# A change to a kernel

A Trainium2 kernel in raw Bass for eight cores. Each change is traced through the code before it is run; then its result is given, and at the end why.

## The inputs

From the reference program:

~~~python
D_MODEL = 1024
BATCH = 8
SEQ = 2048
DEPTH = 1
CHUNK = 64
D_RNN = D_MODEL // 2
RNN_BLOCKS = 8
RNN_BLOCK_W = D_RNN // RNN_BLOCKS
RNN_CONV_W = 4
RG_C = 8.0
ATT_HEAD_DIM = 64
D_ATT = D_MODEL // 2
N_ATT_HEADS = D_ATT // ATT_HEAD_DIM
LOOKBACK = 8
BAND = (LOOKBACK + 1) * CHUNK
REL_CLIP = 128
D_MIX = D_RNN + D_ATT
D_IN = 2 * D_RNN + 3 * D_ATT
D_FF = 2816
FFN_CONV_W = 3
EPS = 1e-6
ADA_SCALE = 0.5
NEG_INF = -1e30
kernel_name = "hybrid_rglru_chunkattn_convffn_adaln"
def setup_inputs(seed: int = 0) -> dict:
    key = jax.random.key(seed)
    ks = jax.random.split(key, 24)
    f32 = jnp.float32
    nrm = lambda k, shape, s: jax.random.normal(k, shape, f32) * s
    u = jax.random.uniform(ks[12], (DEPTH, D_RNN), f32, 0.9, 0.999)
    return {
        "x": nrm(ks[0], (BATCH, SEQ, D_MODEL), 1.0),
        "c": nrm(ks[1], (BATCH, D_MODEL), 1.0),
        "ada_w": nrm(ks[2], (DEPTH, D_MODEL, 6 * D_MODEL), ADA_SCALE * D_MODEL ** -0.5),
        "ada_b": nrm(ks[3], (DEPTH, 6 * D_MODEL), 0.02),
        "norm1_g": 1.0 + nrm(ks[4], (DEPTH, D_MODEL), 0.02),
        "w_in": nrm(ks[5], (DEPTH, D_MODEL, D_IN), D_MODEL ** -0.5),
        "rnn_conv_w": nrm(ks[6], (DEPTH, RNN_CONV_W, D_RNN), RNN_CONV_W ** -0.5),
        "rnn_conv_b": nrm(ks[7], (DEPTH, D_RNN), 0.02),
        "rg_wa": nrm(ks[8], (DEPTH, RNN_BLOCKS, RNN_BLOCK_W, RNN_BLOCK_W), RNN_BLOCK_W ** -0.5),
        "rg_ba": nrm(ks[9], (DEPTH, D_RNN), 0.02),
        "rg_wx": nrm(ks[10], (DEPTH, RNN_BLOCKS, RNN_BLOCK_W, RNN_BLOCK_W), RNN_BLOCK_W ** -0.5),
        "rg_bx": nrm(ks[11], (DEPTH, D_RNN), 0.02),
        "rg_lambda": jnp.log(u) - jnp.log1p(-u),
        "rel_bias": nrm(ks[13], (DEPTH, N_ATT_HEADS, 2 * REL_CLIP + 1), 0.5),
        "w_out": nrm(ks[14], (DEPTH, D_MIX, D_MODEL), D_MIX ** -0.5),
        "norm2_g": 1.0 + nrm(ks[15], (DEPTH, D_MODEL), 0.02),
        "w_up": nrm(ks[16], (DEPTH, D_MODEL, 2 * D_FF), D_MODEL ** -0.5),
        "ffn_conv_w": nrm(ks[17], (DEPTH, FFN_CONV_W, 2 * D_FF), FFN_CONV_W ** -0.5),
        "ffn_conv_b": nrm(ks[18], (DEPTH, 2 * D_FF), 0.02),
        "w_down": nrm(ks[19], (DEPTH, D_FF, D_MODEL), D_FF ** -0.5),
        "final_g": 1.0 + nrm(ks[20], (D_MODEL,), 0.02),
    }
~~~

## The kernel

This version passes the check below. Parts that the changes do not touch are left out, as marked.

~~~python
import contextlib
import numpy as np
import concourse.bass as bass
import concourse.mybir as mybir
from concourse.bass_utils import run_bass_kernel_spmd
F32 = mybir.dt.float32
BF16 = mybir.dt.bfloat16
ALU = mybir.AluOpType
AF = mybir.ActivationFunctionType
S = 2048
D = 1024
NCORE = 8
# ... lines 13 to 20 stand in the diff
TR = {0: (0, 1), 1: (0, 3), 2: (0, 5), 3: (0, 7), 4: (0, 7), 5: (2, 7), 6: (4, 7), 7: (6, 7)}
INP = [(p, mc, t) for p in (0, 1) for t in range(4) for mc in range(4)]
# ... lines 23 to 58 left out
ATT = att_steps()
N_ATT = len(ATT)
def build_program():
    nc = bass.Bass("TRN2", target_bir_lowering=False)
    def din(name, shape):
        return nc.dram_tensor(name, list(shape), F32, kind="ExternalInput").ap()
    xT = din("xT", [D, S])
# ... lines 66 to 76 left out
    rba = din("rba", [128, 4])
    rbx = din("rbx", [128, 4])
    rlam = din("rlam", [128, 4])
# ... lines 80 to 95 stand in the diff
        if at is None:
            at = off[0]
            off[0] += (nbytes + 31) // 32 * 32
            assert off[0] <= SB_END, (name, off[0])
        return nc.alloc_sbuf_tensor_at(name, list(shape), dt, offset=at)
    prm = alloc("prm", [128, 576], F32)
    pc = [0]
    def pslot(n):
        pc[0] += n
        assert pc[0] <= 576
        return prm[:, pc[0] - n:pc[0]]
    p_c, p_adab, p_mod = pslot(8), pslot(48), pslot(48)
    p_n1g, p_n2g, p_nfg = pslot(8), pslot(8), pslot(8)
# ... lines 109 to 119 stand in the diff
    Etab = alloc("Etab", [128, 8, 640], BF16)
    STAGE0 = off[0]
    xfull = alloc("xfull", [128, 8, 2048], F32)
    xrp = alloc("xrp", [128, 4, 2056], BF16, at=STAGE0)
    gg = alloc("gg", [128, 4, 2048], BF16, at=STAGE0 + 16448)
# ... lines 125 to 132 stand in the diff
    t_acc = alloc("t_acc", [128, 1024], F32)
    t_xcb = [alloc("t_xcb%d" % i, [128, 1024], BF16) for i in range(2)]
    t_A = [alloc("t_A%d" % i, [128, 1024], F32) for i in range(2)]
    t_B = [alloc("t_B%d" % i, [128, 1024], F32) for i in range(2)]
    t_C = [alloc("t_C%d" % i, [128, 1024], F32) for i in range(2)]
    rstd = alloc("rstd", [128, 2048], F32, at=TMP0)
    sqb = [alloc("sqb%d" % i, [128, 2048], BF16, at=TMP0 + 8192 + 4096 * i) for i in range(2)]
    wring = [alloc("wring%d" % i, [128, 8, 512], BF16) for i in range(3)]
# ... lines 141 to 162 stand in the diff
        return psum[:, i * 512 + c0:i * 512 + c0 + n]
    def banks2(i):
        return psum[:, i * 512:i * 512 + 1024]
    stack = contextlib.ExitStack()
    def sem(name):
        return stack.enter_context(nc.semaphore("s_" + name))
    prm_in, wg_in, tab_in = sem("prm_in"), sem("wg_in"), sem("tab_in")
# ... lines 170 to 193 stand in the diff
    def w_slot(kind, i):
        n = piece_no[kind, i]
        return n % 3, 16 * (n // 3 + 1)
    def w_free(pe_side, n):
        kind, i = NP[n - 3]
# ... lines 199 to 202 left out
    def sp_program(h):
# ... lines 204 to 206 left out
        for kc in range(8):
            h.dma_start(out=xfull[:, kc, :], in_=xT[kc * 128:(kc + 1) * 128, :]).then_inc(x_in[kc], 16)
# ... lines 209 to 242 stand in the diff
            while issued[0] < min(upto, len(NP)):
                n = issued[0]
                if n >= 3:
                    w_free(h, n)
                kind, i = NP[n]
                h.dma_start(out=wring[n % 3][:], in_=piece_src[kind][:, :, i * 512:(i + 1) * 512]).then_inc(w_in_s[n % 3], 16)
# ... lines 249 to 263 left out
        for what, j, k in MIX:
# ... lines 265 to 272 left out
            elif what == "R" and k in (8, 9):
# ... lines 274 to 279 left out
                h.tensor_tensor(g, g, t_B[hf][:], ALU.mult).then_inc(yr, 1)
            elif what == "M" and j + 2 < 12:
# ... lines 282 to 332 stand in the diff
                h.wait_ge(mod_v, i)
            for jj in range(4):
                j = i * 4 + jj
                for kc in range(8):
                    ins = h.matmul(bank(3, 1, j), slot[:, kc, jj * 128:(jj + 1) * 128], c_bf[:, kc:kc + 1], start=kc == 0, stop=kc == 7)
            ins.then_inc(mod_mm, 1)
        for kc in range(8):
            h.wait_ge(sq1, kc + 1)
            for t in range(4):
                ins = h.matmul(bank(4 + t), ones_bf[:], sqb[kc % 2][:, t * 512:(t + 1) * 512], start=kc == 0, stop=kc == 7)
            ins.then_inc(n1_mm, 1)
            if kc % 2 == 1:
# ... lines 345 to 347 left out
                slot, at = w_slot("ada", i)
# ... lines 349 to 369 left out
        for what, j, k in MIX:
# ... lines 371 to 408 left out
        def values(k):
# ... lines 410 to 416 left out
            for e in range(2):
                pr = slice(e * 64, (e + 1) * 64)
                hh = 2 * c + e
                h.matmul(psum[pr, ob * 512 + c0:ob * 512 + c0 + nco], vt[:, g["gkb"], hh * 64:(hh + 1) * 64], pbuf[k % 4][:, e, 0:nco],
                         start=g["first"], stop=g["last"])
            for e in range(2):
                pr = slice(e * 64, (e + 1) * 64)
                ins = h.matmul(psum[pr, db * 512 + c0:db * 512 + c0 + nco], ones_bf[:, 0:64], pbuf[k % 4][:, e, 0:nco],
                               start=g["first"], stop=g["last"])
            ins.then_inc(pv_mm, 1)
        for k in range(N_ATT + LAG):
            if k < N_ATT:
                scores(k)
            if k >= LAG:
# ... lines 431 to 527 stand in the diff
        h.activation(p_cl, p_lam, AF.Exp, scale=-1.0).then_inc(a_pre, 1)
        h.wait_ge(a_pre, 2)
        h.activation(p_cl, p_cl, AF.Ln, bias=1.0).then_inc(a_pre, 1)
        for kc in range(8):
# ... lines 532 to 534 left out
            h.activation(sqb[kc % 2][:], xfull[:, kc, :], AF.Square).then_inc(sq1, 1)
# ... lines 536 to 539 left out
        for hf in range(2):
# ... lines 541 to 566 left out
        for what, j, k in MIX:
            if what == "I":
                in_evict(j)
            elif what == "R" and k in (0, 3):
                hf = k // 3
                c = 2 * j + hf
                c0 = 8 + hf * 1024
# ... lines 574 to 580 stand in the diff
                             scale=p_cw[:, j * 4 + 3:j * 4 + 4]).then_inc(cv_a, 1)
            elif what == "R" and k in (1, 4):
# ... lines 583 to 594 left out
                h.activation(t_A[hf][:], t_A[hf][:], AF.Exp, bias=p_cl[:, j:j + 1], scale=p_cl[:, j:j + 1]).then_inc(rg_a, 1)
            elif what == "R" and k == 6:
                for hf in range(2):
                    h.wait_ge(a2, 2 * j + hf + 1)
                    h.activation(t_B[hf][:], t_B[hf][:], AF.Sqrt, bias=0.25, scale=-0.25).then_inc(rg_sq, 1)
        for k in range(N_ATT):
            nco, sb = ATT[k]["nco"], 4 * (k % 2)
            h.wait_ge(qk_mm, k + 1)
# ... lines 603 to 693 stand in the diff
        h.wait_ge(c_rdy, 1)
        h.tensor_scalar(c_bf[:], p_tmp, 0.5, None, ALU.mult).then_inc(c_rdy, 1)
        h.wait_ge(a_pre, 3)
        h.tensor_scalar(p_cl, p_cl, -4.0, None, ALU.mult).then_inc(gate_rdy, 1)
        h.tensor_scalar(p_ba, p_ba, 0.5, None, ALU.mult).then_inc(gate_rdy, 1)
        h.tensor_scalar(p_bx, p_bx, 0.5, None, ALU.mult).then_inc(gate_rdy, 1)
# ... lines 700 to 708 left out
        for hf in range(2):
# ... lines 710 to 715 left out
        def in_evict(n):
# ... lines 717 to 721 left out
            if p == 0:
                h.tensor_copy(xrp[:, mc, 8 + t * 512:8 + (t + 1) * 512], bank(n % 3)).then_inc(in_v, 1)
            elif p == 2:
                h.tensor_scalar(qs[:, mc, cs], bank(n % 3), 0.125, None, ALU.mult).then_inc(in_v, 1)
            elif p == 3:
                h.tensor_copy(ks[:, mc, cs], bank(n % 3)).then_inc(in_v, 1)
            else:
# ... lines 729 to 742 stand in the diff
                mod_add(j)
            elif k in (0, 3):
                hf = k // 3
                c = 2 * j + hf
# ... lines 747 to 753 stand in the diff
                for kk in range(3):
# ... lines 755 to 757 left out
                    if kk < 2:
                        if kk == 1:
                            h.wait_ge(cv_v, 2 * c + 1)
                        h.scalar_tensor_tensor(t_acc[:], src, wk, t_acc[:], ALU.mult, ALU.add).then_inc(cv_v, 1)
# ... lines 762 to 770 left out
            elif k in (7, 8):
# ... lines 772 to 775 left out
                h.tensor_tensor(t_C[hf][:], t_C[hf][:], t_B[hf][:], ALU.mult).then_inc(rb, 1)
# ... lines 777 to 779 left out
                if hf == 1:
# ... lines 781 to 786 stand in the diff
                u, c, qt = g["u"], g["c"], g["qt"]
                ob, db = (2, 3) if u % 2 == 0 else (6, 7)
                h.wait_ge(pv_mm, k + 1)
                if u >= 1:
                    h.wait_ge(ya, u)
                h.reciprocal(rden[:], bank(db)).then_inc(rd, 1)
                h.wait_ge(rd, u + 1)
# ... lines 794 to 874 stand in the diff
        block.gpsimd(pool_program)
# ... lines 876 to 888 left out
def prep_shared(ada_w, ada_b, norm1_g, w_in, rnn_conv_w, rnn_conv_b, rg_wa, rg_ba, rg_wx, rg_bx,
                rg_lambda, rel_bias, w_out, norm2_g, w_up, ffn_conv_w, ffn_conv_b, w_down, final_g):
    f = np.float32
    sh = {}
# ... lines 893 to 914 left out
    col = np.arange(640)[None, :]
    idx = np.clip(col - kk, -128, 128) + 128
# ... lines 917 to 927 stand in the diff
           rg_lambda, rel_bias, w_out, norm2_g, w_up, ffn_conv_w, ffn_conv_b, w_down, final_g):
    x = np.asarray(x)
# ... lines 930 to 942 left out
~~~

## The check

Each version is built for the chip and then run in the instruction-level simulator with its race detector on. The run must end, and the outputs must be finite and agree with the reference within bounds. A version can fail by a data race, a semaphore race, a deadlock, NaN or inf, wrong values, a read of memory that it has not written, or a refusal by the build. The simulator fills memory that was never written with NaN and refuses most reads of bytes that still belong to an earlier tile.

## Change 1, to the kernel above

~~~diff
--- before.py
+++ after.py
@@ -13,8 +13,7 @@
 DFF = 2816
 NFC = DFF // 128
 EPS = 1e-6
-NU = 5
-ND = 2
+NU = 4
 B0 = 16512
 SB_END = 229344
 LAG = 3
@@ -80,16 +79,15 @@
     tbias = din("tbias", [8, 128, 640])
     ident = din("ident", [128, 128])
     w_out = din("w_out", [D, D])
-    w_up = din("w_up", [D, 2 * DFF])
+    wup = din("wup", [NFC, 128, 2048])
     fcw = din("fcw", [128, 44 * 3])
     fcb = din("fcb", [128, 44])
-    w_down = din("w_down", [DFF, D])
+    wdn = din("wdn", [8, 128, NFC * 128])
+    x2d = nc.dram_tensor("x2d", [D, S], F32, kind="Internal").ap()
     outT = nc.dram_tensor("outT", [D, S], F32, kind="ExternalOutput").ap()
     ada_v = ada_w.rearrange("(kc p) n -> p kc n", p=128)
     win_v = w_in.rearrange("(kc p) n -> p kc n", p=128)
     wout_v = w_out.rearrange("(kc p) n -> p kc n", p=128)
-    wup_v = w_up.rearrange("(kc p) n -> p kc n", p=128)
-    wdn_v = w_down.rearrange("(kc p) n -> p kc n", p=128)
     off = [B0]
     def alloc(name, shape, dt, at=None):
         nbytes = int(np.prod(shape[1:])) * (4 if dt == F32 else 2)
@@ -109,11 +107,11 @@
     p_gm1, p_gm2 = pslot(8), pslot(8)
     p_cw, p_cb, p_ba, p_bx, p_lam, p_cl = pslot(16), pslot(4), pslot(4), pslot(4), pslot(4), pslot(4)
     p_tmp, p_fcw, p_fcb = pslot(8), pslot(132), pslot(44)
-    p_hz, p_halo = pslot(8), pslot(176)
     sh1, sc1, g1m = p_mod[:, 0:8], p_mod[:, 8:16], p_mod[:, 16:24]
     sh2, sc2, g2m = p_mod[:, 24:32], p_mod[:, 32:40], p_mod[:, 40:48]
+    ones_bf = alloc("ones_bf", [128, 128], BF16)
+    LOW0 = off[0]
     c_bf = alloc("c_bf", [128, 8], BF16)
-    ones_bf = alloc("ones_bf", [128, 128], BF16)
     ident_bf = alloc("ident_bf", [128, 128], BF16)
     wabd = alloc("wabd", [128, 512], BF16)
     wxbd = alloc("wxbd", [128, 512], BF16)
@@ -125,8 +123,6 @@
     qs = alloc("qs", [128, 4, 2048], BF16, at=STAGE0 + 16448 + 16384)
     ks = alloc("ks", [128, 4, 2048], BF16, at=STAGE0 + 16448 + 32768)
     off[0] = STAGE0 + 16448 + 49152
-    DL0 = STAGE0 + 16448 + 16384
-    delta1 = alloc("delta1", [128, 8, 2048], BF16, at=DL0)
     hy = alloc("hy", [128, 8, 2048], BF16)
     vt = alloc("vt", [128, 16, 512], BF16)
     TMP0 = off[0]
@@ -141,22 +137,23 @@
     pbuf = [alloc("pbuf%d" % i, [128, 2, 512], BF16) for i in range(4)]
     rden = alloc("rden", [128, 512], F32, at=TMP0)
     aring = [alloc("aring%d" % i, [128, 8, 512], BF16) for i in range(2)]
-    off[0] = STAGE0
-    h2b = [alloc("h2h%d" % i, [128, 8, 1024], BF16) for i in range(2)]
-    assert off[0] <= DL0
-    HY0 = DL0 + 32768
-    off[0] = HY0
-    sq2 = [alloc("sq2_%d" % i, [128, 1024], BF16) for i in range(2)]
-    rstd2 = alloc("rstd2", [128, 1024], F32)
-    ntmp = [alloc("ntmp%d" % i, [128, 1024], F32) for i in range(2)]
-    CACC0 = off[0]
-    cacc = [alloc("cacc%d" % i, [128, 1024], F32) for i in range(4)]
-    sq3 = [alloc("sq3_%d" % i, [128, 1024], BF16, at=CACC0 + 4096 * i) for i in range(2)]
-    assert off[0] == HY0 + 32768
-    x2h = alloc("x2h", [128, 8, 1024], F32)
-    uring = [alloc("uring%d" % i, [128, 8, 128], BF16) for i in range(NU)]
-    dring = [alloc("dring%d" % i, [128, NFC, 128], BF16) for i in range(ND)]
-    gbuf = alloc("gbuf", [128, NFC, 1024], BF16)
+    h2 = alloc("h2", [128, 8, 2048], BF16, at=STAGE0 + 32832)
+    x2t = [alloc("x2t%d" % i, [128, 8, 512], F32, at=STAGE0 + 98368 + 16384 * i) for i in range(3)]
+    sq2 = [alloc("sq2_%d" % i, [128, 512], BF16, at=STAGE0 + 65600 + 1024 * i) for i in range(2)]
+    rstd2 = [alloc("rstd2_%d" % i, [128, 512], F32, at=STAGE0 + 65600 + 2048 + 2048 * i) for i in range(2)]
+    ntmp = [alloc("ntmp%d" % i, [128, 512], F32, at=STAGE0 + 65600 + 6144 + 2048 * i) for i in range(4)]
+    uring = [alloc("uring%d" % i, [128, 8, 256], BF16, at=LOW0 + 4096 * i) for i in range(NU)]
+    gbuf = alloc("gbuf", [128, NFC, 2048], BF16, at=STAGE0 + 65600)
+    CA0 = STAGE0 + 65600 + 90112
+    ca0 = [[alloc("ca0_%d%d" % (i, k), [128, 1024], F32, at=CA0 + 4096 * (2 * i + k)) for k in range(2)] for i in range(2)]
+    ca1 = [alloc("ca1_%d" % k, [128, 1024], F32, at=CA0 + 4096 * (4 + k)) for k in range(2)]
+    WD1 = LOW0 + 4096 * NU
+    WD2 = CA0 + 24576
+    assert WD2 == STAGE0 + 180288 and WD2 + 3 * 5632 <= SB_END and WD1 + 5 * 5632 <= STAGE0 + 32832
+    wdt = [alloc("wdt%d" % m, [128, NFC, 128], BF16, at=WD2 + 5632 * m if m < 3 else WD1 + 5632 * (m - 3)) for m in range(8)]
+    x2f = [alloc("x2f%d" % i, [128, 8, 512], F32, at=STAGE0 + 32832 + 16384 * i) for i in range(2)]
+    sq3 = [alloc("sq3_%d" % i, [128, 512], BF16, at=LOW0 + 1024 * i) for i in range(2)]
+    rstd3 = [alloc("rstd3_%d" % i, [128, 512], F32, at=LOW0 + 2048 + 2048 * i) for i in range(2)]
     psum = nc.alloc_psum_tensor("psum", [128, 4096], F32)
     psv = psum.rearrange("p (b n) -> p b n", n=512)
     def bank(i, n=512, c0=0):
@@ -170,24 +167,23 @@
     x_in = [sem("x_in%d" % i) for i in range(8)]
     w_in_s = [sem("w_in%d" % i) for i in range(3)]
     a_in = [sem("a_in%d" % i) for i in range(2)]
-    x2_in = [sem("x2_in%d" % i) for i in range(8)]
-    nx_in = [sem("nx_in%d" % i) for i in range(2)]
+    x2_in = [sem("x2_in%d" % i) for i in range(3)]
+    x2_st = [sem("x2_st%d" % i) for i in range(4)]
     u_in = [sem("u_in%d" % i) for i in range(NU)]
-    d_in = [sem("d_in%d" % i) for i in range(ND)]
-    out_st = [sem("out_st%d" % i) for i in range(8)]
+    wd_in = [sem("wd_in%d" % i) for i in range(8)]
+    xf_in = [[sem("xf_in%d_%d" % (i, k)) for k in range(2)] for i in range(2)]
+    out_st = [sem("out_st%d" % i) for i in range(2)]
     cst, c_rdy, gate_rdy, mod_v, gm1_r, xn = (sem(n) for n in ("cst", "c_rdy", "gate_rdy", "mod_v", "gm1_r", "xn"))
     a_pre, sq1, rs1, h1 = (sem(n) for n in ("a_pre", "sq1", "rs1", "h1"))
     n1_mm, mod_mm, in_mm, in_a, in_v = (sem(n) for n in ("n1_mm", "mod_mm", "in_mm", "in_a", "in_v"))
     cv_a, cv_v, xc, rg_mm, rg_t, rg_i, rg_a, rg_sq = (sem(n) for n in ("cv_a", "cv_v", "xc", "rg_mm", "rg_t", "rg_i", "rg_a", "rg_sq"))
     gx, rb, hs, a2, yr = (sem(n) for n in ("gx", "rb", "hs", "a2", "yr"))
     etm, qk_mm, ex, pv_mm, rd, ya = (sem(n) for n in ("etm", "qk_mm", "ex", "pv_mm", "rd", "ya"))
-    gm2_r, out_mm, op_a, op_v, x2a, sq2s, n2_mm, rs2, nt, h2s = (
-        sem(n) for n in ("gm2_r", "out_mm", "op_a", "op_v", "x2a", "sq2s", "n2_mm", "rs2", "nt", "h2s"))
-    up_mm, hza, ci, hzv, cm1, cm, ch1, ch, si, gmul = (
-        sem(n) for n in ("up_mm", "hza", "ci", "hzv", "cm1", "cm", "ch1", "ch", "si", "gmul"))
-    nd1, nsq, nmm, rs2b, nd2 = (sem(n) for n in ("nd1", "nsq", "nmm", "rs2b", "nd2"))
-    dn_mm, dv, xd, fsq, f_mm, rsf, fsc_v, fsc_a, fsc_p = (
-        sem(n) for n in ("dn_mm", "dv", "xd", "fsq", "f_mm", "rsf", "fsc_v", "fsc_a", "fsc_p"))
+    gm2_r, out_mm, x2v, sq2s, n2_mm, rs2, nt, h2s = (
+        sem(n) for n in ("gm2_r", "out_mm", "x2v", "sq2s", "n2_mm", "rs2", "nt", "h2s"))
+    up_mm, ci, cm1, cm, si, gmul = (sem(n) for n in ("up_mm", "ci", "cm1", "cm", "si", "gmul"))
+    dn_mm, dv, fsq, f_mm, rsf, fsc_v, fsc_a, fsc_p = (
+        sem(n) for n in ("dn_mm", "dv", "fsq", "f_mm", "rsf", "fsc_v", "fsc_a", "fsc_p"))
     NP = [(kind, i) for kind, n in (("ada", 4), ("win", 5), ("wout", 2)) for i in range(n)]
     piece_no = {k: n for n, k in enumerate(NP)}
     piece_src = {"ada": ada_v, "win": win_v, "wout": wout_v}
@@ -209,34 +205,38 @@
         h.wait_ge(pv_mm, N_ATT)
         h.wait_ge(ya, 16)
         h.wait_ge(yr, 8)
-        for kc in range(8):
-            h.dma_start(out=x2h[:, kc, :], in_=xT[kc * 128:(kc + 1) * 128, 0:1024]).then_inc(x2_in[kc], 16)
-        for hf in range(2):
-            if hf == 0:
-                for p in range(2):
-                    for kc in range(8):
-                        n = 8 * p + kc
-                        if n < 2:
-                            h.wait_ge(h2s, 8)
-                        elif p == 0 or kc < 2:
-                            h.wait_ge(nsq, n - 1)
-                        if p == 1 and kc >= 2:
-                            h.wait_ge(h2s, 8 + kc - 1)
-                        h.dma_start(out=ntmp[kc % 2][:], in_=xT[kc * 128:(kc + 1) * 128, 1024:2048]).then_inc(nx_in[kc % 2], 16)
-            for m in range(8):
-                if hf == 1 and m % 3 == 2:
-                    h.wait_ge(fsc_p, m // 3 + 1)
-                elif hf == 1:
-                    h.wait_ge(fsc_v, 8 + m - m // 3 + (m % 3 != 2))
+        def load_x(t):
+            for m in range(8):
+                h.dma_start(out=x2t[t % 3][:, m, :], in_=xT[m * 128:(m + 1) * 128, t * 512:(t + 1) * 512]).then_inc(x2_in[t % 3], 16)
+        for t in range(3):
+            load_x(t)
+        for t in range(4):
+            for m in range(8):
+                h.wait_ge(x2v, 8 * t + m + 1)
+                h.dma_start(out=x2d[m * 128:(m + 1) * 128, t * 512:(t + 1) * 512], in_=x2t[t % 3][:, m, :]).then_inc(x2_st[t], 16)
+            if t == 0:
+                h.wait_ge(nt, 8)
+                h.wait_ge(x2_st[0], 128)
+                load_x(3)
+        def load_x2(t):
+            h.wait_ge(x2_st[t], 128)
+            for m in range(8):
+                h.dma_start(out=x2f[t % 2][:, m, :], in_=x2d[m * 128:(m + 1) * 128, t * 512:(t + 1) * 512]).then_inc(xf_in[t % 2][m // 4], 16)
+        h.wait_ge(up_mm, 8 * NFC)
+        load_x2(0)
+        load_x2(1)
+        for t in range(4):
+            for m in range(8):
+                if m % 4 == 3:
+                    h.wait_ge(fsc_p, 2 * t + m // 4 + 1)
                 else:
-                    h.wait_ge(fsc_v, m + 1)
-                h.dma_start(out=outT[m * 128:(m + 1) * 128, hf * 1024:(hf + 1) * 1024], in_=x2h[:, m, :]).then_inc(out_st[m], 16)
-            if hf == 0:
-                for kc in range(8):
-                    h.wait_ge(out_st[kc], 16)
-                    h.dma_start(out=x2h[:, kc, :], in_=xT[kc * 128:(kc + 1) * 128, 1024:2048]).then_inc(x2_in[kc], 16)
-        for m in range(8):
-            h.wait_ge(out_st[m], 32)
+                    h.wait_ge(fsc_v, 6 * t + m - m // 4 + 1)
+                h.dma_start(out=outT[m * 128:(m + 1) * 128, t * 512:(t + 1) * 512], in_=x2f[t % 2][:, m, :]).then_inc(out_st[t % 2], 16)
+            if t + 2 < 4:
+                h.wait_ge(out_st[t % 2], 128)
+                load_x2(t + 2)
+        for i in range(2):
+            h.wait_ge(out_st[i], 256)
     def pool_program(h):
         issued = [0]
         def issue_pieces(upto):
@@ -282,51 +282,54 @@
                 issue_a(j + 2)
             elif what == "I" and j in (48, 64):
                 issue_pieces(issued[0] + 1)
-        h.wait_ge(out_mm, 32)
-        dn = [0]
-        def issue_d():
-            n = dn[0]
-            if n >= ND:
-                h.wait_ge(dn_mm, 2 * (n - ND + 1))
-            m = n % 8
-            for ka, kb in ((0, 8), (8, 16), (16, 22)):
-                h.dma_start(out=dring[n % ND][:, ka:kb, :], in_=wdn_v[:, ka:kb, m * 128:(m + 1) * 128]).then_inc(d_in[n % ND], 16)
-            dn[0] += 1
+        h.wait_ge(pv_mm, N_ATT)
         un = [0]
         def issue_u(upto):
-            while un[0] < min(upto, 2 * 2 * NFC):
+            while un[0] < min(upto, NFC):
                 n = un[0]
-                f, part = (n // 2) % NFC, n % 2
                 if n >= NU:
-                    h.wait_ge(up_mm, n - NU + 1)
-                h.dma_start(out=uring[n % NU][:], in_=wup_v[:, :, part * DFF + f * 128:part * DFF + (f + 1) * 128]).then_inc(u_in[n % NU], 16)
+                    h.wait_ge(up_mm, 8 * (n - NU + 1))
+                h.dma_start(out=uring[n % NU][:].rearrange("p k n -> p (k n)"), in_=wup[n]).then_inc(u_in[n % NU], 16)
                 un[0] += 1
-        def gate(f, hf):
-            k = hf * NFC + f
+        def issue_d(m):
+            h.dma_start(out=wdt[m][:].rearrange("p k n -> p (k n)"), in_=wdn[m]).then_inc(wd_in[m], 16)
+        issue_u(NU)
+        for t in range(4):
+            for m in range(8):
+                i = 8 * t + m
+                if m == 0:
+                    h.wait_ge(rs2, 2 * t + 2)
+                if i >= 4:
+                    h.wait_ge(h2s, i - 3)
+                h.wait_ge(x2v, i + 1)
+                h.tensor_tensor(ntmp[i % 4][:], x2t[t % 3][:, m, :], rstd2[t % 2][:], ALU.mult).then_inc(nt, 1)
+            if t == 2:
+                for m in range(3):
+                    issue_d(m)
+        def gate(f, half):
+            k = 2 * f + half
             h.wait_ge(si, k + 1)
-            h.wait_ge(ch, 2 * k + 2)
-            h.wait_ge(cm, 2 * k + 2)
-            if hf == 1:
-                h.wait_ge(dn_mm, 16)
-            h.tensor_tensor(gbuf[:, f, :], cacc[f % 2][:], cacc[2 + f % 2][:], ALU.mult).then_inc(gmul, 1)
-        issue_u(NU)
-        issue_d()
-        for hf in range(2):
-            for f in range(NFC):
-                issue_u(2 * (hf * NFC + f) + NU)
-                issue_u(2 * (hf * NFC + f) + 1 + NU)
-                if f > 0:
-                    gate(f - 1, hf)
-            gate(NFC - 1, hf)
-            for m in range(8):
-                if dn[0] < min(hf * 8 + m + ND, 16):
-                    issue_d()
-        for m in (2, 5):
-            h.wait_ge(fsc_a, m // 3 + 1)
-            h.wait_ge(rsf, 2 * 2)
-            h.tensor_tensor(x2h[:, m, :], x2h[:, m, :], rstd2[:], ALU.mult).then_inc(fsc_p, 1)
+            h.wait_ge(cm, 4 * f + 2 + half + 1)
+            if f == 0 and half == 0:
+                h.wait_ge(h2s, 32)
+                for t in range(4):
+                    h.wait_ge(x2_st[t], 128)
+            h.tensor_tensor(gbuf[:, f, half * 1024:(half + 1) * 1024], ca0[f % 2][half][:], ca1[half][:], ALU.mult).then_inc(gmul, 1)
+        h.wait_ge(out_mm, 32)
+        for f in range(NFC):
+            gate(f, 0)
+            gate(f, 1)
+            issue_u(f + 1 + NU)
+            if f < 5:
+                issue_d(3 + f)
+        for t in range(4):
+            for m in (3, 7):
+                h.wait_ge(fsc_a, 2 * t + m // 4 + 1)
+                h.wait_ge(rsf, 2 * t + 2)
+                x = x2f[t % 2][:, m, :]
+                h.tensor_tensor(x, x, rstd3[t % 2][:], ALU.mult).then_inc(fsc_p, 1)
     def pe_program(h):
-        h.wait_ge(cst, 3)
+        h.wait_ge(cst, 1)
         def mod_piece(i, slot, ready, landed, at):
             h.wait_ge(landed, at)
             if i >= 1:
@@ -431,97 +434,90 @@
                 values(k - LAG)
         h.wait_ge(ya, 16)
         h.wait_ge(yr, 8)
-        def n2_sum(m):
-            h.wait_ge(sq2s, m + 1)
-            for t in range(2):
-                ins = h.matmul(bank(6 + t), ones_bf[:], sq2[m % 2][:, t * 512:(t + 1) * 512], start=m == 0, stop=m == 7)
-            ins.then_inc(n2_mm, 1)
-        for m in range(8):
-            slot, at = w_slot("wout", m // 4)
+        def n2_sum(i):
+            t, m = i // 8, i % 8
+            h.wait_ge(sq2s, i + 1)
+            if m == 0 and t >= 2:
+                h.wait_ge(rs2, 2 * (t - 2) + 1)
+            h.matmul(bank(6 + t % 2), ones_bf[:], sq2[i % 2][:], start=m == 0, stop=m == 7).then_inc(n2_mm, 1)
+        for i in range(2):
+            slot, at = w_slot("wout", i)
             h.wait_ge(w_in_s[slot], at)
-            mo = (m % 4) * 128
-            for t in range(4):
-                g = m * 4 + t
-                if g >= 3 and (g - 3) % 2 == 0:
-                    h.wait_ge(op_a, (g - 3) // 2 + 1)
-                elif g >= 3:
-                    h.wait_ge(op_v, (g - 3) // 2 + 1)
+        for t in range(4):
+            for m in range(8):
+                g = t * 8 + m
+                slot, at = w_slot("wout", m // 4)
+                mo = (m % 4) * 128
+                if g >= 6:
+                    h.wait_ge(x2v, g - 5)
                 for kc in range(8):
                     y = gg[:, kc, t * 512:(t + 1) * 512] if kc < 4 else hy[:, kc, t * 512:(t + 1) * 512]
-                    ins = h.matmul(bank((80 + g) % 3), wring[slot][:, kc, mo:mo + 128], y, start=kc == 0, stop=kc == 7)
+                    ins = h.matmul(bank(g % 6), wring[slot][:, kc, mo:mo + 128], y, start=kc == 0, stop=kc == 7)
                 ins.then_inc(out_mm, 1)
-            if m >= 1:
-                n2_sum(m - 1)
-        n2_sum(7)
-        def norm2_sum(kc):
-            h.wait_ge(nsq, kc + 1)
-            for t in range(2):
-                ins = h.matmul(bank(4 + t), ones_bf[:], sq2[kc % 2][:, t * 512:(t + 1) * 512], start=kc == 0, stop=kc == 7)
-            ins.then_inc(nmm, 1)
-        def last_sum(hf, m):
-            b = 2 if hf == 0 else 4
-            h.wait_ge(fsq, 8 * hf + m + 1)
-            for t in range(2):
-                ins = h.matmul(bank(b + t), ones_bf[:], sq3[m % 2][:, t * 512:(t + 1) * 512], start=m == 0, stop=m == 7)
-            ins.then_inc(f_mm, 1)
-        for hf in range(2):
-            for f in range(NFC):
-                for part in range(2):
-                    n = 2 * (hf * NFC + f) + part
-                    b0 = (n % 3) * 2
-                    h.wait_ge(u_in[n % NU], 16 * (n // NU + 1))
-                    if n < 3:
-                        h.wait_ge(op_a, 16)
-                        h.wait_ge(op_v, 16)
-                    else:
-                        h.wait_ge(cm, n - 2)
-                    if n == 0:
-                        for kc in range(8):
-                            h.wait_ge(h2s, kc + 1)
-                            for t in range(2):
-                                ins = h.matmul(bank(b0 + t), uring[n % NU][:, kc, :], h2b[hf][:, kc, t * 512:(t + 1) * 512], start=kc == 0, stop=kc == 7)
-                    else:
-                        if hf == 1 and f == 0:
-                            h.wait_ge(h2s, 16)
-                            h.wait_ge(rsf, 2)
-                        for t in range(2):
-                            for kc in range(8):
-                                ins = h.matmul(bank(b0 + t), uring[n % NU][:, kc, :], h2b[hf][:, kc, t * 512:(t + 1) * 512], start=kc == 0, stop=kc == 7)
-                    ins.then_inc(up_mm, 1)
-            if hf == 0:
-                h.wait_ge(rs2, 2)
-            h.wait_ge(cm, 44 * (hf + 1))
-            side = norm2_side("pe") if hf == 0 else iter(())
-            for m in range(8):
-                n = hf * 8 + m
-                h.wait_ge(d_in[n % ND], 48 * (n // ND + 1))
-                for t in range(2):
-                    dg = 2 * n + t
-                    if dg >= 2:
-                        h.wait_ge(dv, dg - 1)
-                    for kc in range(NFC):
-                        if m == 0 and t == 0 and kc in (0, 16, 20):
-                            h.wait_ge(gmul, hf * NFC + {0: 16, 16: 20, 20: 22}[kc])
-                        ins = h.matmul(bank(6 + t), dring[n % ND][:, kc, :], gbuf[:, kc, t * 512:(t + 1) * 512], start=kc == 0, stop=kc == NFC - 1)
-                    ins.then_inc(dn_mm, 1)
-                    for _ in range(2):
-                        u = next(side, ("", 0))
-                        if u[0] == "sum":
-                            norm2_sum(u[1])
-                if m >= 1:
-                    last_sum(hf, m - 1)
-            last_sum(hf, 7)
-    def norm2_side(engine):
-        yield ("load", 0)
-        for kc in range(8):
-            yield ("first", kc)
-            if kc >= 1:
-                yield ("sum", kc - 1)
-        yield ("sum", 7)
-        yield ("load", 8)
-        yield ("rstd", 0)
-        for kc in range(8):
-            yield ("second", kc)
+                if g >= 2:
+                    n2_sum(g - 2)
+        def up_tile(f, part, t):
+            for kc in range(8):
+                ins = h.matmul(bank(4 * part + t), uring[f % NU][:, kc, part * 128:(part + 1) * 128], h2[:, kc, t * 512:(t + 1) * 512],
+                               start=kc == 0, stop=kc == 7)
+            ins.then_inc(up_mm, 1)
+        h.wait_ge(u_in[0], 16)
+        for part in range(2):
+            for t in range(3):
+                if part == 0 and t == 0:
+                    h.wait_ge(h2s, 8)
+                    h.wait_ge(x2v, 28)
+                elif part == 0 and t == 1:
+                    h.wait_ge(h2s, 16)
+                    h.wait_ge(x2v, 32)
+                elif part == 0:
+                    h.wait_ge(h2s, 24)
+                up_tile(0, part, t)
+            if part == 0:
+                n2_sum(30)
+                n2_sum(31)
+        h.wait_ge(h2s, 32)
+        up_tile(0, 0, 3)
+        up_tile(0, 1, 3)
+        for f in range(1, NFC):
+            h.wait_ge(u_in[f % NU], 16 * (f // NU + 1))
+            for part in range(2):
+                h.wait_ge(cm, 4 * (f - 1) + 2 * part + 2)
+                for t in range(4):
+                    up_tile(f, part, t)
+        def last_sum(i):
+            t, m = i // 8, i % 8
+            h.wait_ge(fsq, i + 1)
+            if m == 0 and t >= 2:
+                h.wait_ge(rsf, 2 * (t - 2) + 1)
+            h.matmul(bank(6 + t % 2), ones_bf[:], sq3[i % 2][:], start=m == 0, stop=m == 7).then_inc(f_mm, 1)
+        def down_part(dg, ka, kb):
+            t, m = dg // 8, dg % 8
+            for kc in range(ka, kb):
+                ins = h.matmul(bank(dg % 6), wdt[m][:, kc, :], gbuf[:, kc, t * 512:(t + 1) * 512], start=kc == 0, stop=kc == NFC - 1)
+            if kb == NFC:
+                ins.then_inc(dn_mm, 1)
+        h.wait_ge(cm, 4 * (NFC - 1) + 2)
+        h.wait_ge(gmul, 2 * (NFC - 1))
+        h.wait_ge(wd_in[0], 16)
+        down_part(0, 0, NFC - 1)
+        h.wait_ge(wd_in[1], 16)
+        down_part(1, 0, NFC - 1)
+        h.wait_ge(gmul, 2 * NFC)
+        down_part(0, NFC - 1, NFC)
+        down_part(1, NFC - 1, NFC)
+        for dg in range(2, 32):
+            if dg < 8:
+                h.wait_ge(wd_in[dg], 16)
+            if dg == 4:
+                h.wait_ge(cm, 4 * NFC)
+            if dg >= 6:
+                h.wait_ge(dv, dg - 5)
+            down_part(dg, 0, NFC)
+            if dg >= 3:
+                last_sum(dg - 3)
+        for i in range(29, 32):
+            last_sum(i)
     def act_program(h):
         h.wait_ge(prm_in, 192)
         h.activation(p_tmp, p_c, AF.Tanh, scale=0.5).then_inc(a_pre, 1)
@@ -574,7 +570,7 @@
                 if c == 0:
                     h.wait_ge(in_a, int(EV_A[15]))
                     h.wait_ge(in_v, int(EV_V[15]))
-                    h.wait_ge(cst, 7)
+                    h.wait_ge(cst, 5)
                 else:
                     h.wait_ge(xc, c)
                 h.activation(t_acc[:], xrp[:, j, c0:c0 + 1024], AF.Identity, bias=p_cb[:, j:j + 1],
@@ -603,91 +599,68 @@
             if k >= 4:
                 h.wait_ge(pv_mm, k - 3)
             h.activation(pbuf[k % 4][:, :, 0:nco], psv[:, sb:sb + 2, 0:nco], AF.Exp).then_inc(ex, 1)
-        for m in range(8):
-            for t in (0, 2):
-                g = m * 4 + t
-                h.wait_ge(out_mm, g + 1)
-                h.activation(delta1[:, m, t * 512:(t + 1) * 512], bank((80 + g) % 3), AF.Copy, scale=g1m[:, m:m + 1]).then_inc(op_a, 1)
-            h.wait_ge(x2a, m + 1)
-            if m >= 2:
-                h.wait_ge(n2_mm, m - 1)
-            h.activation(sq2[m % 2][:], x2h[:, m, :], AF.Square).then_inc(sq2s, 1)
-        h.wait_ge(n2_mm, 8)
-        h.activation(rstd2[:], banks2(6), AF.Ln, bias=EPS, scale=1.0 / D).then_inc(rs2, 1)
-        h.wait_ge(rs2, 1)
-        h.activation(rstd2[:], rstd2[:], AF.Exp, scale=-0.5).then_inc(rs2, 1)
-        for kc in range(8):
-            h.wait_ge(nt, kc + 1)
-            h.activation(h2b[0][:, kc, :], ntmp[kc % 2][:], AF.Identity, bias=sh2[:, kc:kc + 1]).then_inc(h2s, 1)
-        def silu(f, hf):
-            n = 2 * (hf * NFC + f)
-            h.wait_ge(cm, n + 1)
-            h.wait_ge(ch, n + 1)
-            h.activation(cacc[f % 2][:], cacc[f % 2][:], AF.Silu).then_inc(si, 1)
-        def side_unit(u):
-            what, kc = u
-            if what == "first":
-                h.wait_ge(nd1, kc + 1)
-                if kc >= 2:
-                    h.wait_ge(nmm, kc - 1)
-                h.activation(sq2[kc % 2][:], ntmp[kc % 2][:], AF.Square).then_inc(nsq, 1)
-            elif what == "rstd":
-                h.wait_ge(nmm, 8)
-                h.activation(rstd2[:], banks2(4), AF.Ln, bias=EPS, scale=1.0 / D).then_inc(rs2b, 1)
-                h.wait_ge(rs2b, 1)
-                h.activation(rstd2[:], rstd2[:], AF.Exp, scale=-0.5).then_inc(rs2b, 1)
-            elif what == "second":
-                h.wait_ge(nt, 8 + kc + 1)
-                h.activation(h2b[1][:, kc, :], ntmp[kc % 2][:], AF.Identity, bias=sh2[:, kc:kc + 1]).then_inc(h2s, 1)
-        for hf in range(2):
-            for f in range(NFC):
-                for part in range(2):
-                    n = 2 * (hf * NFC + f) + part
-                    cidx = part * NFC + f
-                    pu = banks2((n % 3) * 2)
-                    hz = p_hz[:, (n % 2) * 4:(n % 2) * 4 + 4]
-                    hwr = hf * 88 + 2 * cidx
-                    h.wait_ge(up_mm, n + 1)
-                    if n >= 2:
-                        h.wait_ge(ch, n - 1)
-                    h.activation(hz[:, 2:4], pu[:, 0:2], AF.Copy).then_inc(hza, 1)
-                    h.activation(p_halo[:, hwr:hwr + 2], pu[:, 1022:1024], AF.Copy).then_inc(hza, 1)
-                    k = hf * NFC + f
-                    if k >= 2:
-                        h.wait_ge(gmul, k - 1)
-                    if hf == 1 and f == 0:
-                        h.wait_ge(f_mm, 8)
-                    h.activation(cacc[part * 2 + f % 2][:], pu, AF.Identity, bias=p_fcb[:, cidx:cidx + 1],
-                                 scale=p_fcw[:, cidx * 3 + 2:cidx * 3 + 3]).then_inc(ci, 1)
-                    if part == 1:
-                        silu(f, hf)
-            side = norm2_side("act") if hf == 0 else iter(())
-            for m in range(8):
-                for t in range(2):
-                    for _ in range(2):
-                        side_unit(next(side, ("", 0)))
-                h.wait_ge(dv, 2 * (hf * 8 + m) + 2)
-                if m == 0:
-                    h.wait_ge(gmul, NFC * (hf + 1))
-                if m >= 2:
-                    h.wait_ge(f_mm, 8 * hf + m - 1)
-                h.activation(sq3[m % 2][:], x2h[:, m, :], AF.Square).then_inc(fsq, 1)
-            b = 2 if hf == 0 else 4
-            h.wait_ge(f_mm, 8 * hf + 8)
-            if hf == 0:
-                h.wait_ge(nt, 16)
+        for t in range(4):
+            for m in range(8):
+                i = 8 * t + m
+                h.wait_ge(x2v, i + 1)
+                if i >= 2:
+                    h.wait_ge(n2_mm, i - 1)
+                h.activation(sq2[i % 2][:], x2t[t % 3][:, m, :], AF.Square).then_inc(sq2s, 1)
+            h.wait_ge(n2_mm, 8 * t + 8)
+            if t >= 2:
+                h.wait_ge(nt, 8 * (t - 1))
+            h.activation(rstd2[t % 2][:], bank(6 + t % 2), AF.Ln, bias=EPS, scale=1.0 / D).then_inc(rs2, 1)
+            h.wait_ge(rs2, 2 * t + 1)
+            h.activation(rstd2[t % 2][:], rstd2[t % 2][:], AF.Exp, scale=-0.5).then_inc(rs2, 1)
+            for m in range(8):
+                i = 8 * t + m
+                if i == 0:
+                    h.wait_ge(gm2_r, 1)
+                h.wait_ge(nt, i + 1)
+                h.activation(h2[:, m, t * 512:(t + 1) * 512], ntmp[i % 4][:], AF.Identity, bias=sh2[:, m:m + 1],
+                             scale=p_gm2[:, m:m + 1]).then_inc(h2s, 1)
+        def conv_first(f, part, half):
+            cidx = part * NFC + f
+            ca = ca0[f % 2][half] if part == 0 else ca1[half]
+            b0 = 4 * part + 2 * half
+            if f == 0:
+                h.wait_ge(up_mm, (2, 7, 5, 8)[2 * part + half])
             else:
-                h.wait_ge(fsc_v, 8)
-            h.activation(rstd2[:], banks2(b), AF.Ln, bias=EPS, scale=1.0 / D).then_inc(rsf, 1)
-            h.wait_ge(rsf, 2 * hf + 1)
-            h.activation(rstd2[:], rstd2[:], AF.Exp, scale=-0.5).then_inc(rsf, 1)
-            if hf == 1:
-                for m in (2, 5):
-                    h.activation(x2h[:, m, :], x2h[:, m, :], AF.Copy, scale=p_nfg[:, m:m + 1]).then_inc(fsc_a, 1)
+                h.wait_ge(up_mm, 8 * f + 4 * part + 2 * half + 2)
+            if part == 0 and f >= 2:
+                h.wait_ge(gmul, 2 * (f - 2) + half + 1)
+            elif part == 1 and f >= 1:
+                h.wait_ge(gmul, 2 * (f - 1) + half + 1)
+            h.activation(ca[:], banks2(b0), AF.Identity, bias=p_fcb[:, cidx:cidx + 1], scale=p_fcw[:, cidx * 3 + 2:cidx * 3 + 3]).then_inc(ci, 1)
+        def silu(f, half):
+            h.wait_ge(cm, 4 * f + half + 1)
+            h.activation(ca0[f % 2][half][:], ca0[f % 2][half][:], AF.Silu).then_inc(si, 1)
+        for f in range(NFC):
+            conv_first(f, 0, 0)
+            conv_first(f, 0, 1)
+            silu(f, 0)
+            conv_first(f, 1, 0)
+            silu(f, 1)
+            conv_first(f, 1, 1)
+        for t in range(4):
+            for m in range(8):
+                i = 8 * t + m
+                h.wait_ge(dv, i + 1)
+                if i >= 2:
+                    h.wait_ge(f_mm, i - 1)
+                h.activation(sq3[i % 2][:], x2f[t % 2][:, m, :], AF.Square).then_inc(fsq, 1)
+            h.wait_ge(f_mm, 8 * t + 8)
+            if t >= 2:
+                h.wait_ge(fsc_v, 6 * (t - 1))
+                h.wait_ge(fsc_p, 2 * (t - 1))
+            h.activation(rstd3[t % 2][:], bank(6 + t % 2), AF.Ln, bias=EPS, scale=1.0 / D).then_inc(rsf, 1)
+            h.wait_ge(rsf, 2 * t + 1)
+            h.activation(rstd3[t % 2][:], rstd3[t % 2][:], AF.Exp, scale=-0.5).then_inc(rsf, 1)
+            for m in (3, 7):
+                x = x2f[t % 2][:, m, :]
+                h.activation(x, x, AF.Copy, scale=p_nfg[:, m:m + 1]).then_inc(fsc_a, 1)
     def dve_program(h):
         h.memset(ones_bf[:], 1.0).then_inc(cst, 1)
-        h.memset(p_hz, 0.0).then_inc(cst, 1)
-        h.memset(p_halo, 0.0).then_inc(cst, 1)
         h.wait_ge(prm_in, 192)
         h.wait_ge(a_pre, 1)
         h.scalar_tensor_tensor(p_tmp, p_tmp, 1.0, p_c, ALU.add, ALU.mult).then_inc(c_rdy, 1)
@@ -729,14 +702,7 @@
                 h.tensor_copy(vt[:, mc, :], bank(n % 3)).then_inc(in_v, 1)
         for n in range(32):
             in_evict(n)
-        started = False
         for what, j, k in MIX:
-            if what == "I" and not started:
-                started = True
-                h.wait_ge(tab_in, 32)
-                for hh in range(8):
-                    h.memset(Etab[0:64, hh, 576:640], -30000.0).then_inc(etm, 1)
-                    h.memset(Etab[64:128, hh, 0:64], -30000.0).then_inc(etm, 1)
             if what == "I":
                 in_evict(j)
             elif what == "M":
@@ -747,7 +713,7 @@
                 if c == 0:
                     h.wait_ge(in_a, int(EV_A[15]))
                     h.wait_ge(in_v, int(EV_V[15]))
-                    h.wait_ge(cst, 7)
+                    h.wait_ge(cst, 5)
                 h.wait_ge(cv_a, c + 1)
                 if c >= 2:
                     h.wait_ge(rg_mm, 2 * c - 2)
@@ -781,6 +747,10 @@
                     h.wait_ge(hs, c)
                 init = 0.0 if hf == 0 else t_B[0][:, 1023:1024]
                 h.tensor_tensor_scan(t_B[hf][:], t_A[hf][:], t_C[hf][:], init, ALU.mult, ALU.add).then_inc(hs, 1)
+        h.wait_ge(tab_in, 32)
+        for hh in range(8):
+            h.memset(Etab[0:64, hh, 576:640], -30000.0).then_inc(etm, 1)
+            h.memset(Etab[64:128, hh, 0:64], -30000.0).then_inc(etm, 1)
         for k in range(N_ATT):
             g = ATT[k]
             if g["last"]:
@@ -794,81 +764,48 @@
                 h.tensor_tensor(hy[:, 4 + c, qt * 512:(qt + 1) * 512], bank(ob), rden[:], ALU.mult).then_inc(ya, 1)
         h.wait_ge(mod_v, 12)
         h.scalar_tensor_tensor(p_gm2, sc2, 1.0, p_n2g, ALU.add, ALU.mult).then_inc(gm2_r, 1)
-        for m in range(8):
-            for t in (1, 3):
-                g = m * 4 + t
+        for t in range(4):
+            for m in range(8):
+                g = t * 8 + m
+                x = x2t[t % 3][:, m, :]
                 h.wait_ge(out_mm, g + 1)
-                h.tensor_scalar(delta1[:, m, t * 512:(t + 1) * 512], bank((80 + g) % 3), g1m[:, m:m + 1], None, ALU.mult).then_inc(op_v, 1)
-            h.wait_ge(x2_in[m], 16)
-            h.wait_ge(op_a, 2 * m + 1)
-            h.wait_ge(op_v, 2 * m + 1)
-            h.tensor_tensor(x2h[:, m, :], x2h[:, m, :], delta1[:, m, 0:1024], ALU.add).then_inc(x2a, 1)
-        h.wait_ge(rs2, 2)
-        h.wait_ge(gm2_r, 1)
-        h.wait_ge(x2a, 8)
-        for kc in range(8):
-            if kc >= 2:
-                h.wait_ge(h2s, kc - 1)
-            h.scalar_tensor_tensor(ntmp[kc % 2][:], x2h[:, kc, :], p_gm2[:, kc:kc + 1], rstd2[:], ALU.mult, ALU.mult).then_inc(nt, 1)
-        def side_unit(u):
-            what, kc = u
-            d = delta1[:, kc % 8, 1024:2048]
-            b = ntmp[kc % 2]
-            if what == "first":
-                h.wait_ge(nx_in[kc % 2], 16 * (kc // 2 + 1))
-                if kc == 0:
-                    h.wait_ge(op_a, 16)
-                    h.wait_ge(op_v, 16)
-                h.tensor_tensor(b[:], b[:], d, ALU.add).then_inc(nd1, 1)
-            elif what == "second":
-                h.wait_ge(nx_in[kc % 2], 64 + 16 * (kc // 2 + 1))
-                h.tensor_tensor(b[:], b[:], d, ALU.add).then_inc(nd2, 1)
-                h.wait_ge(nd2, kc + 1)
-                h.wait_ge(rs2b, 2)
-                h.scalar_tensor_tensor(b[:], b[:], p_gm2[:, kc:kc + 1], rstd2[:], ALU.mult, ALU.mult).then_inc(nt, 1)
-        for hf in range(2):
-            for f in range(NFC):
-                for part in range(2):
-                    n = 2 * (hf * NFC + f) + part
-                    cidx = part * NFC + f
-                    pu = banks2((n % 3) * 2)
-                    ca = cacc[part * 2 + f % 2]
-                    hz = p_hz[:, (n % 2) * 4:(n % 2) * 4 + 4]
-                    hrd = (1 - hf) * 88 + 2 * cidx
-                    w0 = p_fcw[:, cidx * 3 + 0:cidx * 3 + 1]
-                    w1 = p_fcw[:, cidx * 3 + 1:cidx * 3 + 2]
-                    if hf == 1:
-                        h.wait_ge(hza, 2 * (n - 2 * NFC) + 2)
-                    if n >= 2:
-                        h.wait_ge(ch, n - 1)
-                    h.tensor_copy(hz[:, 0:2], p_halo[:, hrd:hrd + 2]).then_inc(hzv, 1)
-                    h.wait_ge(ci, n + 1)
-                    h.scalar_tensor_tensor(ca[:, 2:1024], pu[:, 1:1023], w1, ca[:, 2:1024], ALU.mult, ALU.add).then_inc(cm1, 1)
-                    h.wait_ge(cm1, n + 1)
-                    h.scalar_tensor_tensor(ca[:, 2:1024], pu[:, 0:1022], w0, ca[:, 2:1024], ALU.mult, ALU.add).then_inc(cm, 1)
-                    h.wait_ge(hzv, n + 1)
-                    h.wait_ge(hza, 2 * n + 2)
-                    h.scalar_tensor_tensor(ca[:, 0:2], hz[:, 1:3], w1, ca[:, 0:2], ALU.mult, ALU.add).then_inc(ch1, 1)
-                    h.wait_ge(ch1, n + 1)
-                    h.scalar_tensor_tensor(ca[:, 0:2], hz[:, 0:2], w0, ca[:, 0:2], ALU.mult, ALU.add).then_inc(ch, 1)
-            side = norm2_side("dve") if hf == 0 else iter(())
-            for m in range(8):
-                if hf == 1:
-                    h.wait_ge(x2_in[m], 32)
-                    h.tensor_tensor(x2h[:, m, :], x2h[:, m, :], delta1[:, m, 1024:2048], ALU.add).then_inc(xd, 1)
-                    h.wait_ge(xd, m + 1)
-                for t in range(2):
-                    dg = 2 * (hf * 8 + m) + t
-                    xt = x2h[:, m, t * 512:(t + 1) * 512]
-                    h.wait_ge(dn_mm, dg + 1)
-                    h.scalar_tensor_tensor(xt, bank(6 + t), g2m[:, m:m + 1], xt, ALU.mult, ALU.add).then_inc(dv, 1)
-                    for _ in range(2):
-                        side_unit(next(side, ("", 0)))
-            h.wait_ge(rsf, 2 * hf + 2)
-            h.wait_ge(dv, 16 * (hf + 1))
-            for m in range(8):
-                if hf == 0 or m % 3 != 2:
-                    h.scalar_tensor_tensor(x2h[:, m, :], x2h[:, m, :], p_nfg[:, m:m + 1], rstd2[:], ALU.mult, ALU.mult).then_inc(fsc_v, 1)
+                if m == 0:
+                    h.wait_ge(x2_in[t % 3], 128 * (t // 3 + 1))
+                h.scalar_tensor_tensor(x, bank(g % 6), g1m[:, m:m + 1], x, ALU.mult, ALU.add).then_inc(x2v, 1)
+        def conv(f, part, half):
+            cidx = part * NFC + f
+            n = 4 * f + 2 * part + half
+            ca = ca0[f % 2][half] if part == 0 else ca1[half]
+            w0 = p_fcw[:, cidx * 3 + 0:cidx * 3 + 1]
+            w1 = p_fcw[:, cidx * 3 + 1:cidx * 3 + 2]
+            b = 2048 * part + 1024 * half
+            a1, a0 = (1, 2) if half == 0 else (0, 0)
+            h.wait_ge(ci, n + 1)
+            h.scalar_tensor_tensor(ca[:, a1:1024], psum[:, b + a1 - 1:b + 1023], w1, ca[:, a1:1024], ALU.mult, ALU.add).then_inc(cm1, 1)
+            h.wait_ge(cm1, n + 1)
+            h.scalar_tensor_tensor(ca[:, a0:1024], psum[:, b + a0 - 2:b + 1022], w0, ca[:, a0:1024], ALU.mult, ALU.add).then_inc(cm, 1)
+        for f in range(NFC):
+            for part in range(2):
+                for half in range(2):
+                    conv(f, part, half)
+        def last_scale(t):
+            h.wait_ge(rsf, 2 * t + 2)
+            h.wait_ge(dv, 8 * t + 8)
+            for m in range(8):
+                if m % 4 != 3:
+                    x = x2f[t % 2][:, m, :]
+                    h.scalar_tensor_tensor(x, x, p_nfg[:, m:m + 1], rstd3[t % 2][:], ALU.mult, ALU.mult).then_inc(fsc_v, 1)
+        for t in range(4):
+            for m in range(8):
+                dg = 8 * t + m
+                x = x2f[t % 2][:, m, :]
+                h.wait_ge(dn_mm, dg + 1)
+                if m % 4 == 0:
+                    h.wait_ge(xf_in[t % 2][m // 4], 64 * (t // 2 + 1))
+                h.scalar_tensor_tensor(x, bank(dg % 6), g2m[:, m:m + 1], x, ALU.mult, ALU.add).then_inc(dv, 1)
+                if t >= 1 and m == 3:
+                    last_scale(t - 1)
+        last_scale(3)
     with stack:
         block = stack.enter_context(nc.Block())
         block.sync(sp_program)
@@ -917,11 +854,13 @@
     sh["tbias"] = np.ascontiguousarray(np.asarray(rel_bias[0], f)[:, idx])
     sh["ident"] = np.eye(128, dtype=f)
     sh["w_out"] = np.ascontiguousarray(np.asarray(w_out[0], f))
-    sh["w_up"] = np.ascontiguousarray(np.asarray(w_up[0], f))
+    wu = np.asarray(w_up[0], f).reshape(8, 128, 2, NFC, 128)
+    sh["wup"] = np.ascontiguousarray(wu.transpose(3, 1, 0, 2, 4).reshape(NFC, 128, 2048))
     fw = np.asarray(ffn_conv_w[0], f)
     sh["fcw"] = np.ascontiguousarray(fw.reshape(3, 44, 128).transpose(2, 1, 0).reshape(128, 132))
     sh["fcb"] = _fm(ffn_conv_b[0])
-    sh["w_down"] = np.ascontiguousarray(np.asarray(w_down[0], f))
+    wd = np.asarray(w_down[0], f).reshape(NFC, 128, 8, 128)
+    sh["wdn"] = np.ascontiguousarray(wd.transpose(2, 1, 0, 3).reshape(8, 128, NFC * 128))
     return sh
 _NC_CACHE = {}
 def kernel(x, c, ada_w, ada_b, norm1_g, w_in, rnn_conv_w, rnn_conv_b, rg_wa, rg_ba, rg_wx, rg_bx,
~~~

### Trace

1. Hunks in order.
 - Constants: NU 5 to 4, ND removed.
 - DRAM: `wup`, `wdn` repacked; internal `x2d` added.
 - `prm`: halo slots removed; `ones_bf` moved below `LOW0`.
 - `delta1`, `h2b`, `x2h`, `dring`, `cacc` removed. `h2`, `x2t`, `sq2`, `rstd2`, `ntmp`, `uring`, `gbuf`, `ca0`, `ca1`, `wdt`, `x2f`, `sq3`, `rstd3` placed by address.
 - Semaphores: `x2_st`, `wd_in`, `xf_in`, `x2v` new.
 - SP: x loaded by 512 columns, x2 spilled and reloaded, outputs stored.
 - Pool: weights, norm multiply, gates, part of the last scale.
 - PE: out-projection on banks `g % 6`, norm sums on 6/7, up on `4 * part + t`, down on `dg % 6`.
 - ACT and DVE: matching loops; `cst` 7 to 5 (3 to 1 is on PE); `Etab` memsets moved after MIX.
 - Host: matching repacks.

2. Space. B0 16512 + prm 2304 + ones 256 gives LOW0 = 19072. c_bf 32, ident 256, wabd and wxbd 1024 each and Etab 10240 give STAGE0 = 31648. WD2 = 31648 + 180288 = 211936; three `wdt` of 5632 end at 228832, under 229344. WD1 = 35456 and five tiles end at 63616, under STAGE0 + 32832 = 64480. The asserts hold.

3. Do the overlays land on dead bytes? `uring` covers LOW0 to STAGE0+3808: constants, Etab, start of `xrp`. Pool issues it after `h.wait_ge(pv_mm, N_ATT)` and after its own gate multiplies, which follow the conv reads. `wdt[3..7]` cover the rest of `xrp` and most of `gg`, and are issued after `h.wait_ge(out_mm, 32)`. `wdt[0..2]` cover `aring`; DVE's `mod_v` 12 wait precedes the `x2v` that Pool waited on. `x2t` covers STAGE0+98368 to +147520, `vt` and the temporaries; SP waits `pv_mm`, `ya`, `yr`. These close.

4. `sq2`, `rstd2`, `ntmp` occupy STAGE0+65600 to +79936. `hy` rows kc 0..3 end at +81984, and the out-projection reads `hy` only for kc 4..7. No live byte is hit. `gbuf` covers +65600 to +155712; the first gate waits `h2s` 32, all `x2_st` at 128 and `out_mm` 32. CA0 at +155712 covers wring[1], wring[2] and pbuf, whose reads end before `h2s` can feed the up tiles. `x2f` lies on `h2`, loaded after `up_mm` 176. `sq3` and `rstd3` lie on uring[0..1], written after `dv`, hence after the up matmuls.

5. `cst`: two DVE memsets are removed, so 7 becomes 5 and the first value becomes 1. The Etab memsets still follow `tab_in` 32, on DVE before its attention loop; PE's `etm` wait is in lines left out. Nothing printed shows a cycle.

6. Out-projection sync. Tile g writes `bank(g % 6)`; `h.wait_ge(x2v, g - 5)` at g=6 waits 1, the read of tile 0; at g=31 it waits 26, the read of tile 25, also bank 1. The ring closes. `n2_sum(8)` at g=10 needs `sq2s` 9, after ACT's first eight `h2s`. Those need `nt`, which needs `rs2` 2, which needs `n2_mm` 8, issued at g=9. There is no cycle. `load_x(3)` waits `nt` 8 and `x2_st[0]` 128; `nt` follows `rs2` and so the squares of x2t[0]. DVE then waits `x2_in[0]` 256. Closed.

7. Hand-over from out-projection to up-projection. Last tiles by bank: g=26 on 2, 27 on 3, 28 on 4, 29 on 5, 30 on 0, 31 on 1. DVE reads tile g and posts `x2v` g+1. `up_tile(0, 0, 0)` writes bank 0 after `h.wait_ge(h2s, 8)` and `h.wait_ge(x2v, 28)`. Bank 0's last reader is tile 30, which posts `x2v` 31. Does another wait supply 31?

8. Before that tile PE passed `x2v` 26 at g=31, and `n2_sum(29)`, which waits `sq2s` 30. ACT's square of i=29 waited `x2v` 30; the square of i=30, needing 31, posts `sq2s` 31. `n2_sum(30)` and `n2_sum(31)` come only after `if part == 0:` tiles t=0..2. `u_in[0]` 16 comes from a DMA issued before the out-projection. `h2s` 8 belongs to t=0 and reaches only early tiles. So the strongest guarantee is 30, one short. DVE's read of bank 0 for g=30 and PE's `start=True` write of bank 0 are unordered. The Trainium skill's PSUM page says two engines on one bank and quadrant must be guarded by a semaphore; the chip does not arbitrate.

9. Could timing hide it? DVE's read starts at `out_mm` 31 while PE runs tile 31 and `n2_sum(29)`, so in practice it may end first. That is a schedule, not an order; a race detector looks for the order.

10. Neighbours: t=1 on bank 1 waits `x2v` 32, and t=2 on bank 2 follows it. Part 1 writes banks 4, 5 and 6; bank 6's norm read is covered by `h2s` 24. Banks 3 and 7 at t=3 follow `h2s` 32. Only bank 0 is open.

11. Up and conv. First-trip thresholds (2, 7, 5, 8) match the order p0 t0..2, p1 t0..2, p0 t3, p1 t3. Middle f=10: PE waits `cm` 38 and 40, both halves of the part in f=9. `ca0` reuse at f=10, half 0 waits `gmul` 17, the gate of f=8; `ca1` waits 19. At f=0 Pool fetches piece 4 after `up_mm` 8; the slots agree. Half 1 of the convolution reads back across the bank edge, covered by `cm` of half 1. Slices: half 0 uses ca[1:1024] with 1023 columns and ca[2:1024] with 1022; both match.

12. Down. Banks 0..3 start after `cm` 86; `gmul` 44 implies `cm` 88 before `last_sum(0)` writes bank 6. `dv` dg-5 closes the six-bank ring. `xf_in` thresholds 64 and 128 fit four DMAs per group, and the next load waits `out_st` 128. SP store m=6, t=0 waits `fsc_v` 6, its sixth DVE scale. These close.

13. Weighing. Layout, counts and cycles close on the printed lines. One gap stays: bank 0 is rewritten after `x2v` 28 where 31 is needed, and the other paths give 30. Values may still come out right on a favourable schedule. The forecast is that the race detector reports PE's write against DVE's read on bank 0.

Verdict before the run: it fails with a data race (chance of passing: 12 in 100).

### Result

The version failed with a data race.

~~~text
PsumBankConflict: PSUM bank conflict (core 0): DVE READ(psum) and the earlier PE WRITE(psum) both use PSUM bank 0, partitions 0-31, and nothing orders them: the earlier instruction is PE instruction #2272 and engine DVE is only synchronized with PE instructions through #2260.
Prior Instruction I-3612 :  PE Matmult out=[dt.float32@psum_set:[[4096, 128], [1, 512]]] in=[dt.bfloat16@h2_79_set+2048:[[16384, 128], [1, 512]], dt.bfloat16@uring0_91_set+256:[[2048, 128], [1, 128]]] start_tensor_calc=False stop_tensor_calc=False tile_size=(128, 128) tile_position=(0, 0) 
Current Instruction I-7562 : DVE TensorScalarPtr out=[dt.float32@x2t0_80_set+3072:[[4096, 128], [1, 512]]] in=[dt.float32@psum_set:[[4096, 128], [1, 512]], dt.float32@prm_43_set+78:[[576, 128], [1, 1]], dt.float32@x2t0_80_set+3072:[[4096, 128], [1, 512]]] op0=AluOpType.mult reverse0=False op1=AluOpType.add reverse1=False apply_transpose=False is_tensor_scalar_addr=False is_scalar_tensor_tensor=True is_tensor_tensor_scan=False negate_second_output=False  update:S[s_x2v]++1
~~~

## Trying a fix

Steps 7 and 8 found it. PE #2272 writes bank 0 from `h2+2048` and `uring0+256`, so `up_tile(0, 0, 0)` at kc=1; DVE reads `x2t0+3072`, so g=30. The repair must wait for `x2v` 31 before that tile's first matmul; 28 falls short.

~~~diff
--- before.py
+++ after.py
@@ -467,5 +467,5 @@
                 if part == 0 and t == 0:
                     h.wait_ge(h2s, 8)
-                    h.wait_ge(x2v, 28)
+                    h.wait_ge(x2v, 31)
                 elif part == 0 and t == 1:
                     h.wait_ge(h2s, 16)
~~~

DVE posts `x2v` 31 on its read of out-projection tile 30, so bank 0 is free before the up tile starts. DVE needs only `out_mm` 31, already issued by PE, and x loaded earlier, so no cycle arises. Banks 1 to 7 already have sufficient waits, and the later up, gate, down and reload counts close on the printed lines. The remaining risk is a fault in the unrun second part that this first report hid. Chance of passing: 86 in 100.

The patched version passed the check.

The patched version passed, so the simulator now finds bank 0's hand-over ordered and no second fault behind it; it was not run on a chip. The patch cures the fault. It gives up only the overlap of `up_tile(0, 0, 0)` with DVE's work on tile 30, since `n2_sum(29)` already gave PE `x2v` 30. The change stays whole.

## Why change 1 failed

The rule comes from the Trainium skill's PSUM page: accesses of two engines to one bank and quadrant must be ordered by a semaphore. Before the change, each of the first three up-projection tiles waited `op_a` 16 and `op_v` 16, which count all 32 evictions of the out-projection.

A run on a chip could go wrong, depending on timing: the page says that colliding accesses raise PSUM_COLLISION and that the reads return wrong data. The `start=True` write can also replace tile 30's sums before they are read.

The trace in hindsight. The forecast was right, by the true cause. Steps 7 and 8 decided it and hold. Step 9 left open whether the read would end first; the message lists the PE write as the earlier instruction, so on the simulated schedule it did not. The patched version, differing in this one wait, supports step 10's "Only bank 0 is open" in the simulator. Step 5's `etm` wait on PE and part of step 3's liveness argument rest on left-out lines.

To carry over. When a new phase uses the PSUM banks by a different map than the phase before it, compute for each bank the last tile that used it, and check that some wait on the writing engine, anywhere before its first write to that bank, guarantees directly or through other waits that this tile's read has ended.
